# A change to a kernel

A Trainium2 kernel in Tile. Each change is traced through the code before it is run; then its result is given, and at the end why.

## The inputs

From the reference program:

~~~python
D_MODEL = 1024
BATCH = 1
SEQ = 1024
DEPTH = 2
HEAD_DIM = 64
A_Q_HEADS = 4
A_KV_HEADS = 2
A_RADIUS = 128
B_WIDTH = 256
SHORT_CONV = 3
C_HEADS = 4
C_Q_RANK = 256
C_KV_RANK = 128
C_NOPE_DIM = 64
C_ROPE_DIM = 32
C_V_DIM = 64
C_Q_BLOCK = 128
ROPE_THETA = 10000.0
D_HEADS = 4
D_PATTERNS = ((128, 1), (512, 4), (2048, 16))
REL_BUCKETS = 32
REL_MAX_DISTANCE = 1024
N_BIAS_HEADS = A_Q_HEADS + D_HEADS * len(D_PATTERNS)
MIX_WIDTH = A_Q_HEADS * HEAD_DIM + B_WIDTH + C_HEADS * C_V_DIM + D_HEADS * HEAD_DIM
IN_SPLITS = (A_Q_HEADS * HEAD_DIM, A_KV_HEADS * HEAD_DIM, A_KV_HEADS * HEAD_DIM,
             B_WIDTH, B_WIDTH, B_WIDTH,
             C_Q_RANK, C_KV_RANK, C_ROPE_DIM) + (D_HEADS * HEAD_DIM,) * (3 * len(D_PATTERNS))
IN_WIDTH = sum(IN_SPLITS)
D_FF = ((8 * D_MODEL // 3 + 127) // 128) * 128
FFN_CONV = 3
EPS = 1e-6
NEG = -1e30
kernel_name = 'hybrid_parallel_mixer_encoder'
_drawn_inputs = setup_inputs
def setup_inputs(seed: int = 0) -> dict:
    key = jax.random.key(seed)
    ks = jax.random.split(key, 18)
    f32 = jnp.float32
    def nrm(k, shape, scale):
        return jax.random.normal(k, shape, f32) * scale
    L = DEPTH
    return {
        'x': nrm(ks[0], (BATCH, SEQ, D_MODEL), 1.0),
        'c': nrm(ks[1], (BATCH, D_MODEL), 1.0),
        'positions': jnp.tile(jnp.arange(SEQ, dtype=jnp.int32)[None, :], (BATCH, 1)),
        'rel_bias': nrm(ks[2], (REL_BUCKETS, N_BIAS_HEADS), 0.5),
        'w_mod': nrm(ks[3], (L, D_MODEL, 6 * D_MODEL), 0.5 * D_MODEL ** -0.5),
        'b_mod': nrm(ks[4], (L, 6 * D_MODEL), 0.01),
        'norm_g': 1.0 + nrm(ks[5], (L, 4, D_MODEL), 0.1),
        'w_in': nrm(ks[6], (L, D_MODEL, IN_WIDTH), D_MODEL ** -0.5),
        'a_sink': nrm(ks[7], (L, A_Q_HEADS), 0.5),
        'b_conv': nrm(ks[8], (L, SHORT_CONV, B_WIDTH), SHORT_CONV ** -0.5),
        'c_norm_q': 1.0 + nrm(ks[9], (L, C_Q_RANK), 0.1),
        'c_norm_kv': 1.0 + nrm(ks[10], (L, C_KV_RANK), 0.1),
        'c_w_uq': nrm(ks[11], (L, C_Q_RANK, C_HEADS * (C_NOPE_DIM + C_ROPE_DIM)), C_Q_RANK ** -0.5),
        'c_w_ukv': nrm(ks[12], (L, C_KV_RANK, C_HEADS * (C_NOPE_DIM + C_V_DIM)), C_KV_RANK ** -0.5),
        'w_out': nrm(ks[13], (L, MIX_WIDTH, D_MODEL), MIX_WIDTH ** -0.5),
        'w_up': nrm(ks[14], (L, D_MODEL, 2 * D_FF), D_MODEL ** -0.5),
        'ffn_conv': nrm(ks[15], (L, FFN_CONV, 2 * D_FF), FFN_CONV ** -0.5),
        'w_down': nrm(ks[16], (L, D_FF, D_MODEL), D_FF ** -0.5),
    }
def setup_inputs(seed=0):
    import zlib
    import numpy as np
    out = dict(_drawn_inputs(seed))
    spreads = {}
    factors = {'a_sink': 200.0, 'c_norm_q': 8.0, 'c_norm_kv': 4.906, 'rel_bias': 4.291}
    for name, (base, spread) in spreads.items():
        noise = np.random.default_rng([zlib.crc32(name.encode()), seed]).standard_normal(out[name].shape)
        drawn = base * np.exp(spread * noise) if base else spread * noise
        out[name] = __import__('jax').numpy.asarray(drawn.astype(out[name].dtype))
    for name, factor in factors.items():
        out[name] = (out[name] * factor).astype(out[name].dtype)
    return out
~~~

## The kernel

This version passes the check below. Parts that the changes do not touch are left out, as marked.

~~~python
import math
from contextlib import ExitStack
from itertools import cycle
import numpy as np
import concourse.bass as bass
import concourse.tile as tile
from concourse import mybir
F32 = mybir.dt.float32
F32R = mybir.dt.float32r
I32 = mybir.dt.int32
AF = mybir.ActivationFunctionType
ALU = mybir.AluOpType
AX = mybir.AxisListType
PSUM = bass.MemoryType.PSUM
DRAM = bass.MemoryType.DRAM
DEPTH = 2
D = 1024
S = 1024
KT = 8
DFF = 2816
FT = DFF // 128
EPS = 1e-6
NEG = -1e30
THRESHOLDS = (15, 27, 50, 91, 166, 305, 559)
_P = {}
# ... lines 26 to 30 left out
PW = _o
OH_LEN = (511, 383, 511, 255)
OH_ZERO = (255, 191, 255, 127)
OH_STRIDE = (1, 1, 4, 8)
OH_RADIUS = (128, 64, 64, 128)
OH_STEP = (1, 1, 1, 2)
OH_OFF = (0, 511, 894, 1405)
OH_W = 1660
BIAS_W = (384, 256, 384, 128)
TILES_IN = {"ak": [256], "aq": [0, 128], "cq": [1280, 1408], "ckv": [1536],
# ... lines 41 to 45 left out
ORDER_IN = [(n, i) for n in ("ak", "aq", "dk0", "dq0", "dk1", "dq1", "dk2", "dq2", "bc", "bh", "bb", "cq", "ckv")
            for i in range(len(TILES_IN[n]))]
IDX_IN = {k: j for j, k in enumerate(ORDER_IN)}
def _columns(name, i):
    c = np.arange(TILES_IN[name][i], TILES_IN[name][i] + 128)
    if name == "aq":
        c = np.concatenate([np.arange(64 * i, 64 * i + 64), np.arange(64 * i + 128, 64 * i + 192)])
    return c
def _bucket(rel):
    n = abs(rel)
    b = n if n < 8 else 8 + sum(n >= t for t in THRESHOLDS)
    return b + (16 if rel > 0 else 0)
def _one_hot():
    oh = np.zeros((33, OH_W), np.float32)
    for off, ln, zero, st, rad, step in zip(OH_OFF, OH_LEN, OH_ZERO, OH_STRIDE, OH_RADIUS, OH_STEP):
        for u in range(ln):
            rel = zero - u
            oh[_bucket(rel * st) if abs(rel) <= rad and rel % step == 0 else 32, off + u] = 1.0
    return oh
class Trunk:
    def __init__(self, ctx, tc, a, dbg=None):
        self.ctx, self.tc, self.nc, self.a, self.dbg = ctx, tc, tc.nc, a, dbg or {}
        self.last = None
    def pool(self, name, bufs=1, **kw):
        return self.ctx.enter_context(self.tc.tile_pool(name=name, bufs=bufs, **kw))
    def dump(self, name, ap, idx=None):
        if name in self.dbg:
            t = self.dbg[name]
            self.nc.sync.dma_start(t if idx is None else t[idx], ap)
    def tmp(self, tag):
        return self.t4.tile([128, 1026], F32, name=f"t{tag}", tag=f"t{tag}")[:, :1024]
    def small(self, w=32, dt=F32):
        return self.sm.tile([128, w], dt, name="sm", tag="sm")
    def split(self, hi, lo, src, eng=None):
        self.nc.scalar.activation(hi, src, AF.Copy)
        (eng or self.nc.gpsimd).tensor_sub(lo, src, hi.bitcast(F32))
    def weight(self, src, n=1024, pool=None, tags=("wh", "wl"), eng=None):
        nc = self.nc
        raw = self.raw.tile([128, 1024], F32, name="raw", tag="raw")
        nc.sync.dma_start(raw[:, :n], src)
        wh = (pool or self.w).tile([128, 1024], F32R, name=tags[0], tag=tags[0])
        wl = (pool or self.w).tile([128, 1024], F32R, name=tags[1], tag=tags[1])
        self.split(wh[:, :n], wl[:, :n], raw[:, :n], eng)
        return wh, wl
    def gather(self, src, q, op):
        nc, f = self.nc, q // 32
        t = self.tmp("b")
        nc.vector.transpose(t[:, :q], src)
        r = self.small()
        nc.vector.tensor_reduce(r[:, :f], t[:, :q].rearrange("p (f i) -> p f i", i=32), axis=AX.X, op=op)
        b = self.small()
        nc.vector.tensor_copy(b[0:64, :f], r[64:128, :f])
        nc.vector.tensor_tensor(r[0:64, :f], r[0:64, :f], b[0:64, :f], op=op)
        nc.vector.tensor_copy(b[0:32, :f], r[32:64, :f])
        nc.vector.tensor_tensor(r[0:32, :f], r[0:32, :f], b[0:32, :f], op=op)
        return r
    def replicate(self, r, f):
        self.nc.vector.tensor_copy(r[32:64, :f], r[0:32, :f])
        self.nc.vector.tensor_copy(r[64:128, :f], r[0:64, :f])
    def spread(self, dst, r, f):
        n = dst.shape[0]
        self.nc.vector.transpose(dst.rearrange("p (f i) -> p f i", i=32),
                                 r.unsqueeze(2).broadcast_to([n, f, 32]))
    def rsqrt_mean(self, r, f, n):
        nc = self.nc
        q, y, z = self.small(), self.small(), self.small()
        q, y, z = q[0:32, :f], y[0:32, :f], z[0:32, :f]
        nc.vector.tensor_scalar(q, r[0:32, :f], 1.0 / n, EPS, op0=ALU.mult, op1=ALU.add)
        nc.vector.tensor_scalar(y.bitcast(I32), q.bitcast(I32), 1, None, op0=ALU.logical_shift_right)
        nc.vector.tensor_scalar(y.bitcast(I32), y.bitcast(I32), -1, 0x5F3759DF, op0=ALU.mult, op1=ALU.add)
        for i in range(3):
            nc.vector.tensor_mul(z, y, y)
            nc.vector.tensor_mul(z, z, q)
            nc.vector.tensor_scalar(z, z, -0.5, 1.5, op0=ALU.mult, op1=ALU.add)
            nc.vector.tensor_mul(r[0:32, :f] if i == 2 else y, y, z)
# ... lines 121 to 135 left out
    def setup(self):
        nc, a = self.nc, self.a
        c = self.const
        self.par = c.tile([128, PW], F32, name="par")
        nc.sync.dma_start(self.par, a["par"])
        self.ones = c.tile([128, 1], F32, name="ones")
        nc.vector.memset(self.ones, 1.0)
        self.cact = c.tile([128, KT], F32, name="cact")
        nc.scalar.activation(self.cact, self.par[:, _P["c"]:_P["c"] + KT], AF.Silu)
        self.mod = c.tile([128, DEPTH * 48], F32, name="mod")
        self.gm = c.tile([128, DEPTH * 32], F32, name="gm")
    def open_h(self, name):
        self.hctx = ExitStack()
        p = self.hctx.enter_context(self.tc.tile_pool(name=name, bufs=1, side="right"))
        order = (6, 7, 0, 1, 2, 3, 4, 5)
        t = {k: (p.tile([128, S], F32R, name=f"hh{k}"), p.tile([128, S], F32R, name=f"hl{k}")) for k in order}
        self.hh, self.hl = [t[k][0] for k in range(KT)], [t[k][1] for k in range(KT)]
    def tables(self):
        nc, a, tc = self.nc, self.a, self.tc
        c = self.const
        self.ident = c.tile([128, 128], F32, name="ident")
        nc.sync.dma_start(self.ident, a["ident"])
        self.csk = c.tile([128, 8, 32], F32, name="csk")
        with tc.tile_pool(name="tab", bufs=1) as p:
            oh = p.tile([33, OH_W], F32, name="oh")
            nc.sync.dma_start(oh, a["onehot"])
            tb = p.tile([33, 16], F32, name="tb")
            nc.vector.memset(tb, NEG)
            nc.sync.dma_start(tb[0:32], a["rel_bias"])
            row = p.tile([16, OH_W], F32, name="row")
            for i in range(0, OH_W, 512):
                e = min(OH_W, i + 512)
                ps = self.psc.tile([128, 512], F32, name="pm", tag="psc")
# ... lines 169 to 175 left out
            pi = p.tile([128, 8], I32, name="pi")
            nc.sync.dma_start(pi, a["positions"])
            pf = p.tile([128, 8], F32, name="pf")
            nc.vector.tensor_copy(pf, pi)
            fr = p.tile([128, 16], F32, name="fr")
            nc.sync.dma_start(fr, a["freq"])
            tl = lambda n: p.tile([128, 128], F32, name=n)
# ... lines 183 to 186 left out
            magic = 12582912.0
            def nearest(dst, src, scale):
                nc.vector.tensor_scalar(dst, src, scale, magic, op0=ALU.mult, op1=ALU.add)
                nc.vector.tensor_scalar(dst, dst, magic, None, op0=ALU.subtract)
            def fma(dst, x, s, y):
                nc.vector.scalar_tensor_tensor(dst, x, s, y, op0=ALU.mult, op1=ALU.add)
# ... lines 193 to 216 left out
            tbl = p.tile([128, 8, 64], F32, name="tbl")
# ... lines 218 to 223 left out
            for i in range(2):
                ps = self.psc.tile([128, 512], F32, name="pm", tag="psc")
                for j in range(4):
                    nc.tensor.transpose(ps[0:64, 128 * j:128 * j + 128], tbl[:, 4 * i + j, :], self.ident)
                cs = p.tile([64, 512], F32, name="cs", tag="cs")
                nc.vector.tensor_copy(cs, ps[0:64, :])
                nc.sync.dma_start(self.csd[:, 512 * i:512 * i + 512], cs)
    def mod_chunk(self, l, j):
        nc = self.nc
        ps = self.psc.tile([128, 512], F32, name="pm", tag="psc")
        for u in range(2):
            acc = self.mc.tile([128, 512], F32, name="mc", tag="mc")
            for k in range(KT):
                w = self.mr.tile([128, 512], F32, name="mr", tag="mr")
                at = 1024 * j + 512 * u
                nc.sync.dma_start(w, self.a["w_mod"][l, 128 * k:128 * k + 128, at:at + 512])
                s = self.cact[:, k:k + 1]
                if k == 0:
                    nc.vector.tensor_scalar(acc, w, s, None, op0=ALU.mult)
                else:
                    nc.vector.scalar_tensor_tensor(acc, w, s, acc, op0=ALU.mult, op1=ALU.add)
            for t in range(4):
                nc.tensor.matmul(ps[:, 4 * u + t:4 * u + t + 1], acc[:, 128 * t:128 * t + 128], self.ones,
                                 start=True, stop=True)
        o = l * 48 + j * 8
        nc.vector.tensor_add(self.mod[:, o:o + 8], ps[:, 0:8], self.par[:, _P["bmod"] + o:_P["bmod"] + o + 8])
        g = {1: 0, 2: 1, 4: 2, 5: 3}.get(j)
        if g is not None:
            gm = self.gm[:, l * 32 + g * 8:l * 32 + g * 8 + 8]
            ng = self.par[:, _P["ng"] + l * 32 + g * 8:_P["ng"] + l * 32 + g * 8 + 8]
            if j in (1, 4):
                nc.vector.scalar_tensor_tensor(gm, self.mod[:, o:o + 8], 1.0, ng, op0=ALU.add, op1=ALU.mult)
            else:
                nc.vector.tensor_mul(gm, self.mod[:, o:o + 8], ng)
    def col(self, l, g, k):
        return self.gm[:, l * 32 + g * 8 + k:l * 32 + g * 8 + k + 1]
    def shift(self, l, j, k):
        return self.mod[:, l * 48 + j * 8 + k:l * 48 + j * 8 + k + 1]
    def modulated(self, src, l, g, j, half):
        nc = self.nc
        hs = slice(512 * half, 512 * half + 512)
        rs = self.rstd(src, hs, D)
        for k in range(KT):
            t = self.tmp("abc"[k % 3])[:, :512]
            nc.vector.scalar_tensor_tensor(t, src[k][:, hs], self.col(l, g, k), rs, op0=ALU.mult, op1=ALU.mult)
            nc.scalar.activation(self.hh[k][:, hs], t, AF.Identity, bias=self.shift(l, j, k))
            nc.vector.scalar_tensor_tensor(self.hl[k][:, hs], t, self.shift(l, j, k),
                                           self.hh[k][:, hs].bitcast(F32), op0=ALU.add, op1=ALU.subtract)
    def residual(self, y, l, g, half, xsrc):
        nc = self.nc
        hs = slice(512 * half, 512 * half + 512)
        rs = self.rstd(y, hs, D)
        for k in range(KT):
            x = self.raw.tile([128, 1024], F32, name="raw", tag="raw")[:, :512]
            nc.sync.dma_start(x, xsrc[128 * k:128 * k + 128, hs])
            nc.vector.scalar_tensor_tensor(y[k][:, hs], y[k][:, hs], self.col(l, g, k), rs,
                                           op0=ALU.mult, op1=ALU.mult)
            nc.gpsimd.tensor_add(y[k][:, hs], y[k][:, hs], x)
    def mm3(self, ps, wh, wl, xh, xl, first, last):
        nc = self.nc
        nc.tensor.matmul(ps, wh, xh, start=first, stop=False, skip_group_check=True)
        nc.tensor.matmul(ps, wh, xl, start=False, stop=False, skip_group_check=True)
        return nc.tensor.matmul(ps, wl, xh, start=False, stop=last, skip_group_check=True)
    def project(self, l, name, i):
        wh, wl = self.weight(self.a["w_in"][l, IDX_IN[(name, i)]])
        for half in range(2):
            ps = self.pj.tile([128, 512], F32, name="pj", tag="pj")
            hs = slice(512 * half, 512 * half + 512)
            for k in range(KT):
                ks = slice(128 * k, 128 * k + 128)
                self.mm3(ps, wh[:, ks], wl[:, ks], self.hh[k][:, hs], self.hl[k][:, hs], k == 0, k == KT - 1)
            yield half, ps
    def perm(self, ap, r):
        return ap.rearrange("p (r l) -> p l r", r=r) if r > 1 else ap.unsqueeze(2)
    def heads_k(self, l, name, i, r=1):
        nc = self.nc
        ks = [self.kp.tile([128, S], F32R, name="ks", tag="ks") for _ in range(2)]
        for half, ps in self.project(l, name, i):
# ... lines 302 to 310 left out
    def heads_q(self, l, name, i, r=1):
        nc = self.nc
        qh = [self.qp.tile([128, S], F32R, name="qh", tag="qh") for _ in range(2)]
        ql = self.qlp.tile([128, S], F32R, name="ql", tag="ql")
        for half, ps in self.project(l, name, i):
# ... lines 316 to 323 left out
        return [(qh[h], ql[64 * h:64 * h + 64]) for h in range(2)]
    def tokens(self, ap, tt, r):
        if r == 1:
            return ap[:, 128 * tt:128 * tt + 128]
        n = 8 // r
        return ap.rearrange("p (l r) -> p r l", r=r)[:, tt // n, 128 * (tt % n):128 * (tt % n) + 128]
    def new_v(self):
        v = self.vp.tile([128, 8, 384], F32, name="v", tag="v")
        self.nc.gpsimd.memset(v[:].rearrange("p t (h c) -> p t h c", h=4)[:, :, :, 64:96], 1.0)
        return v
    def put_v(self, v, tt, ps, n):
        dst = v[:, tt, 0:6 * n // 4].rearrange("p (h c) -> p h c", c=96)[:, :, 0:64]
        self.nc.scalar.activation(dst, ps.rearrange("p (h c) -> p h c", c=64), AF.Copy)
    def values(self, l, src, n, r=1, extra=None):
# ... lines 338 to 341 left out
        for tt in range(8):
            ps = self.pj.tile([128, 512], F32, name="pj", tag="pj")
# ... lines 344 to 354 left out
    def bias_tile(self, row, kind):
        nc = self.nc
        b = self.bp.tile([128, 384], F32, name="bias", tag="bias")
        x = self.brep[kind][row % 4, 0:1, 127:128]
        w = BIAS_W[kind]
        nc.sync.dma_start(b[:, :w], bass.AP(tensor=x.tensor, offset=x.offset, ap=[[OH_LEN[kind] - 1, 128], [1, w]]))
        return b
    def behind(self):
        return self.tc.issue_after(self.last.ins) if self.last is not None else ExitStack()
    def scores(self, ps, ks, kt, q, q0, q1, first=True):
        nc = self.nc
        qh, ql = q
        b = ql.start_partition()
        c = slice(128 * kt, 128 * kt + 128)
        with self.behind():
            nc.tensor.matmul(ps, ks[:, c], qh[:, q0:q1], start=first, stop=False, skip_group_check=True)
        self.last = nc.tensor.matmul(ps, ks[b:b + 64, c], ql[:, q0:q1], start=False, stop=True, skip_group_check=True)
    def weigh(self, o, v, h, pieces, s, n, scale=1.0):
        nc = self.nc
        seen = set()
        for at in range(0, n, 512):
            w = min(512, n - at)
            nc.scalar.activation(s[:, at:at + w], s[:, at:at + w], AF.Exp, scale=scale)
            for c0, k, tt, off in pieces:
                if at <= off < at + w:
                    nc.tensor.matmul(o[0:96, c0:c0 + k], v[:, tt, 96 * h:96 * h + 96], s[:, off:off + k],
                                     start=c0 // 512 not in seen, stop=False, skip_group_check=True)
                    seen.add(c0 // 512)
    def denominators(self, o, q, nat=lambda x: x, out=lambda x: x):
        t = self.tmp("n")
        self.nc.vector.transpose(out(t[0:32, :q]), nat(o[64:96, :q]))
        return t[0:32, :q].rearrange("p (f i) -> p f i", i=32)[:, :, 0]
    def normalise(self, dst, src, q, b, den):
        nc, f = self.nc, q // 32
        r = self.small()
        nc.vector.reciprocal(r[0:32, :f], den)
        nc.vector.tensor_copy(r[32:64, :f], r[0:32, :f])
        if b:
            nc.vector.tensor_copy(r[64:128, :f], r[0:64, :f])
        t = self.tmp("n")
        self.spread(t[b:b + 64, :q], r[b:b + 64, :f], f)
        if dst is None:
            dst = t[b:b + 64, :q]
        nc.vector.tensor_mul(dst, src, t[b:b + 64, :q])
        return dst
    def store_mix(self, row, ap):
        self.nc.sync.dma_start(self.mixd[row:row + 64, :], ap)
    def attend_a(self, l, h, ks, q, v, bias):
        nc = self.nc
        o = self.po.tile([128, 1024], F32, name="po", tag="po")
        es = self.small()
        for half in range(2):
            self.half_a(l, h, half, ks, q, v, bias, o, es)
        den = self.denominators(o, 1024)
        nc.vector.tensor_add(es[0:32, :32], es[0:32, :32], den)
        self.store_mix(64 * h, self.normalise(None, o[0:64], 1024, 0, es[0:32, :32]))
    def half_a(self, l, h, half, ks, q, v, bias, o, es):
        nc = self.nc
        base = 512 * half
        s = next(self.sp).tile([128, 2048], F32, name="s", tag="s")
        pieces, cover = [], {0: [], 1: [], 2: []}
        for j in range(8):
            w0 = 128 * (j - 1)
            q0, q1 = max(base, w0), min(base + 512, w0 + 384)
            if q1 <= q0:
                continue
            n = q1 - q0
            ps = self.psc.tile([128, 512], F32, name="psc", tag="psc")
            self.scores(ps[:, :n], ks, j, q, q0, q1)
            off = 512 * (j % 3) + q0 - base
            nc.vector.scalar_tensor_tensor(s[:, off:off + n], ps[:, :n], 0.125, bias[:, q0 - w0:q1 - w0],
                                           op0=ALU.mult, op1=ALU.add)
            pieces.append((q0, n, j, off))
            cover[j % 3].append((q0 - base, q1 - base))
        for slot, c in cover.items():
            at = 0
            for x0, x1 in sorted(c) + [(512, 512)]:
                if x0 > at:
                    nc.gpsimd.memset(s[:, 512 * slot + at:512 * slot + x0], NEG)
                at = x1
        mx = self.tmp("a")[:, :512]
        nc.vector.tensor_max(mx, s[:, 0:512], s[:, 512:1024])
        nc.vector.tensor_max(mx, mx, s[:, 1024:1536])
        r = self.gather(mx, 512, ALU.max)
        sink = self.par[:, _P["sink"] + 4 * l + h:_P["sink"] + 4 * l + h + 1]
        nc.vector.tensor_scalar(r[0:32, :16], r[0:32, :16], sink[0:32], None, op0=ALU.max)
        self.replicate(r, 16)
        m = self.tmp("c")[:, :512]
        self.spread(m, r[:, :16], 16)
        s3 = s[:, 0:1536].rearrange("p (s q) -> p s q", s=3)
        nc.vector.tensor_sub(s3, s3, m.unsqueeze(1).broadcast_to([128, 3, 512]))
        nc.scalar.activation(es[0:32, 16 * half:16 * half + 16], r[0:32, :16], AF.Exp, scale=-1.0, bias=sink[0:32])
        self.weigh(o, v, h // 2, pieces, s, 1536)
    def group_a(self, l):
        nc = self.nc
        ks = self.heads_k(l, "ak", 0)
        qs = self.heads_q(l, "aq", 0)
        self.kr = self.cp.tile([128, 8, 32], F32, name="kr", tag="kr")
        v = self.values(l, self.a["w_av"][l], 128, extra=(self.kr, 32))
        for i in range(2):
            if i:
                qs = self.heads_q(l, "aq", 1)
            for j in range(2):
                h = 2 * j + i
                bias = self.bias_tile(h, 0)
                self.attend_a(l, h, ks[j], qs[j], v, bias)
    def scores_d(self, p, h, ks, q):
        nc = self.nc
        s = next(self.sp).tile([128, 2048], F32, name="s", tag="s")
        bias = self.bias_tile(4 + 4 * p + h, 1 + p)
        pieces = []
        def put(off, ps, n, bc0, reps=1):
            if reps == 1:
                nc.vector.scalar_tensor_tensor(s[:, off:off + n], ps[:, :n], 0.125, bias[:, bc0:bc0 + n],
                                               op0=ALU.mult, op1=ALU.add)
            else:
                w = n // reps
                v3 = lambda x: x.rearrange("p (a b) -> p a b", a=reps)
                nc.vector.scalar_tensor_tensor(v3(s[:, off:off + n]), v3(ps[:, :n]), 0.125,
                                               bias[:, bc0:bc0 + w].unsqueeze(1).broadcast_to([128, reps, w]),
                                               op0=ALU.mult, op1=ALU.add)
        if p == 0:
            for j in range(8):
                w0 = 128 * j - 64
                q0, q1 = max(0, w0), min(S, w0 + 256)
                ps = self.psc.tile([128, 512], F32, name="psc", tag="psc")
                self.scores(ps[:, :q1 - q0], ks, j, q, q0, q1)
                off = 1024 * (j % 2)
                put(off + q0, ps, q1 - q0, q0 - w0)
                for a, b in ((q0, min(q1, 512)), (max(q0, 512), q1)):
                    if b > a:
                        pieces.append((a, b - a, j, off + a))
            nc.gpsimd.memset(s[:, 960:1024], NEG)
            nc.gpsimd.memset(s[:, 1024:1088], NEG)
        elif p == 1:
            for kt in range(2):
                for i in range(0, 4, 2):
                    ps = self.psc.tile([128, 512], F32, name="psc", tag="psc")
                    for u in range(2):
                        r = i + u
                        self.scores(ps[:, 256 * u:256 * u + 256], ks, 2 * r + kt, q, 256 * r, 256 * r + 256,
                                    first=u == 0)
                        pieces.append((256 * r, 256, 2 * r + kt, 1024 * kt + 256 * r))
                    put(1024 * kt + 256 * i, ps, 512, 128 - 128 * kt, 2)
        else:
            for i in range(0, 8, 4):
                ps = self.psc.tile([128, 512], F32, name="psc", tag="psc")
                for u in range(4):
                    j = i + u
                    self.scores(ps[:, 128 * u:128 * u + 128], ks, j, q, 128 * j, 128 * j + 128, first=u == 0)
                    pieces.append((128 * j, 128, j, 128 * j))
                put(128 * i, ps, 512, 0, 4)
        return s, pieces
    def attend_d(self, l, p, h, ks, q, v):
# ... lines 509 to 522 left out
        new = self.dmp.tile([128, 32], F32, name="dm", tag=f"dm{h}")
# ... lines 524 to 530 left out
        o = self.po.tile([128, 1024], F32, name="po", tag="po")
        self.weigh(o, v, h, pieces, s, 1024 * slots)
        b = 64 * (h % 2)
        if h % 2 == 0 and p == 0:
            self.dacc[h // 2] = self.ap.tile([128, S], F32, name="dacc", tag=f"dacc{h // 2}")
        acc = self.dacc[h // 2][b:b + 64]
        den = self.denominators(o, 1024, nat, v3)
        if p == 0:
            self.dden[h] = self.dmp.tile([32, 32], F32, name="dden", tag=f"dden{h}")
# ... lines 540 to 555 left out
    def group_d(self, l, p):
        r = (1, 4, 8)[p]
        ks = self.heads_k(l, f"dk{p}", 0, r)
        qs = self.heads_q(l, f"dq{p}", 0, r)
        v = self.values(l, self.a["w_dv"][l, p], 256, r)
        for i in range(2):
            if i:
                ks = self.heads_k(l, f"dk{p}", 1, r)
                qs = self.heads_q(l, f"dq{p}", 1, r)
            for j in range(2):
                self.attend_d(l, p, 2 * i + j, ks[j], qs[j], v)
    def group_b(self, l):
        nc = self.nc
        for i in range(2):
            cw = lambda t: self.par[:, _P["bconv"] + l * 6 + t * 2 + i:_P["bconv"] + l * 6 + t * 2 + i + 1]
            c = self.kp.tile([128, 1026], F32, name="u", tag="ks")
            t = self.kp.tile([128, 1026], F32, name="u", tag="ks")
            for half, ps in self.project(l, "bc", i):
                nc.scalar.activation(c[:, 512 * half:512 * half + 512], ps, AF.Copy)
            nc.gpsimd.memset(t[:, 0:1], 0.0)
            nc.gpsimd.memset(t[:, 1025:1026], 0.0)
            for half, ps in self.project(l, "bh", i):
                nc.vector.tensor_mul(t[:, 1 + 512 * half:513 + 512 * half], c[:, 512 * half:512 * half + 512], ps)
            o = self.kp.tile([128, 1026], F32, name="u", tag="ks")[:, :1024]
            self.conv3(o, t, cw)
            for half, ps in self.project(l, "bb", i):
                hs = slice(512 * half, 512 * half + 512)
                nc.vector.tensor_mul(o[:, hs], o[:, hs], ps)
            nc.sync.dma_start(self.mixd[256 + 128 * i:384 + 128 * i, :], o)
    def conv3(self, o, t, cw):
        nc = self.nc
        nc.vector.tensor_scalar(o, t[:, 0:1024], cw(0), None, op0=ALU.mult)
        for i in (1, 2):
            nc.vector.scalar_tensor_tensor(o, t[:, i:i + 1024], cw(i), o, op0=ALU.mult, op1=ALU.add)
    def latent_projections(self, l):
        out = {}
        for name, n in (("ckv", 1), ("cq", 2)):
            out[name] = []
            for i in range(n):
                pool, tag = (self.kp, "ks") if name == "ckv" else (self.lr, "lat")
                x = pool.tile([128, S], F32, name="lat", tag=tag)
                for half, ps in self.project(l, name, i):
                    self.nc.scalar.activation(x[:, 512 * half:512 * half + 512], ps, AF.Copy)
                out[name].append(x)
        return out
    def latents(self, l, raws):
        nc = self.nc
        out = {}
        for name, n, g in (("ckv", 1, _P["cnkv"] + l), ("cq", 2, _P["cnq"] + 2 * l)):
            raw = raws[name]
            hi = [self.lp.tile([128, S], F32R, name=f"{name}h{i}") for i in range(n)]
            lo = [self.lp.tile([128, S], F32R, name=f"{name}l{i}") for i in range(n)]
            for half in range(2):
                hs = slice(512 * half, 512 * half + 512)
                rs = self.rstd(raw, hs, 128 * n)
                for i in range(n):
                    nc.vector.scalar_tensor_tensor(raw[i][:, hs], raw[i][:, hs], self.par[:, g + i:g + i + 1], rs,
                                                   op0=ALU.mult, op1=ALU.mult)
                    self.split(hi[i][:, hs], lo[i][:, hs], raw[i][:, hs])
            out[name] = (hi, lo)
        return out
    def key_rope(self):
        nc = self.nc
        kr, kt = self.kr, self.lp.tile([128, 8, 32], F32, name="krt")
        t = self.lp.tile([128, 8, 16], F32, name="krm", tag="krm")
        cos, sin = self.csk[:, :, 0:16], self.csk[:, :, 16:32]
        nc.vector.tensor_mul(kt[:, :, 0:16], kr[:, :, 0:16], cos)
        nc.vector.tensor_mul(t, kr[:, :, 16:32], sin)
        nc.vector.tensor_sub(kt[:, :, 0:16], kt[:, :, 0:16], t)
        nc.vector.tensor_mul(kt[:, :, 16:32], kr[:, :, 16:32], cos)
        t = self.lp.tile([128, 8, 16], F32, name="krm", tag="krm")
        nc.vector.tensor_mul(t, kr[:, :, 0:16], sin)
        nc.vector.tensor_add(kt[:, :, 16:32], kt[:, :, 16:32], t)
        krh = self.lp.tile([128, S], F32R, name="krh")
        krl = self.lp.tile([128, S], F32R, name="krl")
        for i in range(2):
            ps = self.psc.tile([128, 512], F32, name="pm", tag="psc")
            for j in range(4):
                nc.tensor.transpose(ps[0:32, 128 * j:128 * j + 128], kt[:, 4 * i + j, :], self.ident)
            hs = slice(512 * i, 512 * i + 512)
            nc.scalar.activation(krh[64:96, hs], ps[0:32, :], AF.Copy)
            nc.vector.tensor_sub(krl[64:96, hs], ps[0:32, :], krh[64:96, hs].bitcast(F32))
        return krh, krl
    def group_c(self, l, raw):
        nc = self.nc
        lat = self.latents(l, raw)
        (qnh, qnl), (kvh, kvl) = lat["cq"], lat["ckv"]
        kvh, kvl = kvh[0], kvl[0]
        krh, krl = self.key_rope()
        uqh, uql = self.weight(self.a["w_uq"][l])
        ukh, ukl = self.weight(self.a["w_ukv"][l], 512)
        v = self.new_v()
        for tt in range(8):
            ts = slice(128 * tt, 128 * tt + 128)
            ps = self.pj.tile([128, 512], F32, name="pj", tag="pj")
            nc.tensor.matmul(ps[:, :256], kvh[:, ts], ukh[:, 256:512], start=True, stop=False)
            nc.tensor.matmul(ps[:, :256], kvh[:, ts], ukl[:, 256:512], start=False, stop=False)
            nc.tensor.matmul(ps[:, :256], kvl[:, ts], ukh[:, 256:512], start=False, stop=True)
            self.put_v(v, tt, ps[:, :256], 256)
        for h in range(4):
            if h % 2 == 0:
                kh = [self.kp.tile([128, S], F32R, name="ks", tag="ks") for _ in range(2)]
                kl = [self.kp.tile([128, S], F32R, name="ks", tag="ks") for _ in range(2)]
                for half in range(2):
                    hs = slice(512 * half, 512 * half + 512)
                    ps = self.pj.tile([128, 512], F32, name="pj", tag="pj")
                    cs = slice(64 * h, 64 * h + 128)
                    self.mm3(ps, ukh[:, cs], ukl[:, cs], kvh[:, hs], kvl[:, hs], True, True)
                    for j in range(2):
                        src = ps[64 * j:64 * j + 64]
                        nc.scalar.activation(kh[j][0:64, hs], src, AF.Copy)
                        nc.vector.tensor_sub(kl[j][0:64, hs], src, kh[j][0:64, hs].bitcast(F32))
                for j in range(2):
                    nc.gpsimd.tensor_copy(kh[j][64:96, :], krh[64:96, :])
                    nc.gpsimd.tensor_copy(kl[j][64:96, :], krl[64:96, :])
            qh = self.qp.tile([128, S], F32R, name="qh", tag="qh")
            ql = self.qlp.tile([128, S], F32R, name="ql", tag="ql")
            for half in range(2):
                hs = slice(512 * half, 512 * half + 512)
                ps = self.pj.tile([128, 512], F32, name="pj", tag="pj")
                for k in range(2):
                    cs = slice(512 * k + 128 * h, 512 * k + 128 * h + 128)
                    self.mm3(ps, uqh[:, cs], uql[:, cs], qnh[k][:, hs], qnl[k][:, hs], k == 0, k == 1)
                nc.scalar.activation(qh[0:64, hs], ps[0:64], AF.Copy)
                nc.vector.tensor_sub(ql[0:64, hs], ps[0:64], qh[0:64, hs].bitcast(F32))
                t, u = self.tmp("c"), self.tmp("n")
                nc.vector.tensor_mul(t[64:96, :512], ps[64:96], self.cs[64:96, hs])
                nc.vector.tensor_mul(u[64:96, :512], ps[96:128], self.cs[96:128, hs])
                nc.gpsimd.tensor_add(t[64:96, :512], t[64:96, :512], u[64:96, :512])
                self.split(qh[64:96, hs], ql[64:96, hs], t[64:96, :512])
            o = self.po.tile([128, 1024], F32, name="po", tag="po")
            for quarter in range(4):
                self.attend_c(l, h, quarter, kh[h % 2], kl[h % 2], qh, ql, v, o)
            self.store_mix(512 + 64 * h, self.normalise(None, o[0:64], 1024, 0, self.denominators(o, 1024)))
    def attend_c(self, l, h, quarter, kh, kl, qh, ql, v, o):
        nc = self.nc
        q0 = 256 * quarter
        qs = slice(q0, q0 + 256)
        s = next(self.sp).tile([128, 2048], F32, name="s", tag="s")
        pieces = []
        for i in range(4):
            ps = self.psc.tile([128, 512], F32, name="psc", tag="psc")
            for u in range(2):
                kt = 2 * i + u
                ts = slice(128 * kt, 128 * kt + 128)
                with self.behind():
                    self.last = self.mm3(ps[:, 256 * u:256 * u + 256], kh[0:96, ts], kl[0:96, ts], qh[0:96, qs],
                                         ql[0:96, qs], u == 0, True)
                pieces.append((q0, 256, kt, 256 * kt))
            nc.scalar.activation(s[:, 512 * i:512 * i + 512], ps, AF.Copy)
        mx = self.tmp("a")
        nc.vector.tensor_max(mx, s[:, 0:1024], s[:, 1024:2048])
        nc.vector.tensor_max(mx[:, :512], mx[:, 0:512], mx[:, 512:1024])
        nc.vector.tensor_max(mx[:, :256], mx[:, 0:256], mx[:, 256:512])
        r = self.gather(mx[:, :256], 256, ALU.max)
        self.replicate(r, 8)
        m = self.tmp("c")[:, :256]
        self.spread(m, r[:, :8], 8)
        for i in range(2):
            s3 = s[:, 1024 * i:1024 * i + 1024].rearrange("p (s q) -> p s q", s=4)
            nc.vector.tensor_sub(s3, s3, m.unsqueeze(1).broadcast_to([128, 4, 256]))
        self.weigh(o, v, h, pieces, s, 2048, 96.0 ** -0.5)
    def mixer(self, l):
        tc, nc = self.tc, self.nc
        with ExitStack() as e:
            p = lambda n, b: e.enter_context(tc.tile_pool(name=f"{n}{l}", bufs=b))
            sp, self.cp = p("sp", 4), p("cp", 1)
            self.sp = cycle([sp])
            self.vp, self.kp, self.qp, self.qlp = p("vp", 1), p("kp", 4), p("qp", 2), p("qlp", 1)
            with ExitStack() as e2:
                p2 = lambda n, b: e2.enter_context(tc.tile_pool(name=f"{n}{l}", bufs=b))
                self.bp, self.ap, self.dmp = p2("bp", 1), p2("ap", 1), p2("dmp", 2)
                self.dm, self.dacc, self.dden = {}, {}, {}
                self.group_a(l)
                for i in range(3):
                    if l == 0:
                        self.mod_chunk(0, (2, 4, 3)[i])
                    self.group_d(l, i)
                self.group_b(l)
            with tc.tile_pool(name=f"lr{l}", bufs=2) as self.lr:
                raw = self.latent_projections(l)
                self.hctx.close()
                with tc.tile_pool(name=f"lp{l}", bufs=1, side="right") as self.lp, ExitStack() as e3:
                    sq = e3.enter_context(tc.tile_pool(name=f"sq{l}", bufs=2, side="right"))
                    self.sp = cycle([sp, sq, sp])
                    self.cs = self.lp.tile([128, S], F32, name="cs")
                    nc.sync.dma_start(self.cs[64:128, :], self.csd)
                    self.group_c(l, raw)
    def project_out(self, l, y):
        nc = self.nc
        with self.tc.tile_pool(name=f"wo{l}", bufs=1) as wo:
            ws = [self.weight(self.a["w_out"][l, m], pool=wo if m < 7 else None,
                              tags=(f"oh{m}", f"ol{m}") if m < 7 else ("wh", "wl")) for m in range(8)]
            for k in range(KT):
                raw = self.raw.tile([128, 1024], F32, name="raw", tag="raw")
                nc.sync.dma_start(raw, self.mixd[128 * k:128 * k + 128, :])
                for half in range(2):
                    hs = slice(512 * half, 512 * half + 512)
                    self.split(self.hh[k][:, hs], self.hl[k][:, hs], raw[:, hs], nc.vector)
            for half in range(2):
                hs = slice(512 * half, 512 * half + 512)
                for m in range(8):
                    ps = self.pj.tile([128, 512], F32, name="pj", tag="pj")
                    for k in range(KT):
                        ks = slice(128 * k, 128 * k + 128)
                        self.mm3(ps, ws[m][0][:, ks], ws[m][1][:, ks], self.hh[k][:, hs], self.hl[k][:, hs],
                                 k == 0, k == KT - 1)
                    nc.scalar.activation(y[m][:, hs], ps, AF.Copy)
    def ffn(self, l, y):
        nc = self.nc
        with ExitStack() as e:
            p = lambda n, b: e.enter_context(self.tc.tile_pool(name=f"{n}{l}", bufs=b))
            fw, fa = p("fw", 4), p("fa", 3)
            def up_weights(m):
                return self.weight(self.a["w_up"][l, m], pool=fw, tags=("uh", "ul"))
            def up(w, u, half):
                ps = self.pj.tile([128, 512], F32, name="pj", tag="pj")
                hs = slice(512 * half, 512 * half + 512)
                for k in range(KT):
                    ks = slice(128 * k, 128 * k + 128)
                    self.mm3(ps, w[0][:, ks], w[1][:, ks], self.hh[k][:, hs], self.hl[k][:, hs], k == 0, k == KT - 1)
                nc.scalar.activation(u[:, 1 + 512 * half:513 + 512 * half], ps, AF.Copy)
            def gated(t):
                ws = [up_weights(m) for m in (t, FT + t)]
                us = []
                for i in range(2):
                    u = self.t4.tile([128, 1026], F32, name=f"u{i}", tag="t" + "cn"[i])
# ... lines 783 to 796 left out
                ah = fa.tile([128, S], F32R, name="ah", tag="ah")
                al = fa.tile([128, S], F32R, name="al", tag="al")
                self.split(ah[:], al[:], cv[0][:])
                return ah, al
            def down(c, acts, wd):
                for half in range(2):
                    hs = slice(512 * half, 512 * half + 512)
                    for m in range(8):
                        ms = slice(128 * m, 128 * m + 128)
                        ps = self.psc.tile([128, 512], F32, name="psc", tag="psc")
# ... lines 807 to 823 left out
    def background(self, l, j):
        if l == 0 and j == 0:
            self.mod_chunk(0, 5)
        elif l + 1 < DEPTH and j < 7:
            self.mod_chunk(l + 1, (1, 0, 2, 4, 3, 5)[j - 1])
    def run(self):
        nc, tc, a = self.nc, self.tc, self.a
        self.const = self.pool("const")
        self.raw, self.w = self.pool("raw", 2), self.pool("w", 2)
        self.t4, self.sm, self.mc, self.mr = (self.pool(n, b) for n, b in (("t4", 1), ("sm", 8), ("mc", 1), ("mr", 2)))
        self.pj, self.psc = self.pool("pj", 2, space=PSUM), self.pool("psc", 2, space=PSUM)
        self.po = self.pool("po", 2, space=PSUM)
        dram = self.pool("dram", 1, space=DRAM)
        self.mixd = dram.tile([D, S], F32, name="mixd")
        self.xd = dram.tile([D, S], F32, name="xd")
        self.brow = dram.tile([16, OH_W], F32, name="brow")
        self.csd = dram.tile([64, S], F32, name="csd")
        self.brep = [dram.tile([4, 128, n], F32, name=f"brep{i}") for i, n in enumerate(OH_LEN)]
        self.setup()
        xsrc = a["x"]
        def residuals(name):
            ctx = ExitStack()
            p = ctx.enter_context(tc.tile_pool(name=name, bufs=1))
            return ctx, [p.tile([128, S], F32, name=f"y{k}") for k in range(KT)]
        ctx, y = residuals("yin")
# ... lines 849 to 895 left out
    def packed(w):
        return w.reshape(KT, 128, -1).transpose(1, 0, 2).reshape(128, -1)
# ... lines 898 to 921 left out
def build(tc, aps, dbg=None):
    with ExitStack() as ctx:
        Trunk(ctx, tc, aps, dbg).run()
def kernel(**inputs):
# ... lines 926 to 930 left out
    for n, v in arrays.items():
        aps[n] = nc.dram_tensor(f"in_{n}_dram", v.shape, mybir.dt.from_np(v.dtype), kind="ExternalInput").ap()
        feed[f"in_{n}_dram"] = v
    aps["out"] = nc.dram_tensor("out_0_dram", (D, S), F32, kind="ExternalOutput").ap()
# ... lines 935 to 939 left out
~~~

## The check

Each version is built for the chip and then run in the instruction-level simulator with its race detector on. The run must end, and the outputs must be finite and agree with the reference within bounds. A version can fail by a data race, a semaphore race, a deadlock, NaN or inf, wrong values, a read of memory that it has not written, or a refusal by the build. The simulator fills memory that was never written with NaN and refuses most reads of bytes that still belong to an earlier tile. Tile gives a tile its slot at its first write; tiles of one tag take their slots in the order in which the code first writes them, while other ready work may be reordered; a deadlock over slots is found when the kernel is built.

## Change 1, to the kernel above

~~~diff
--- before.py
+++ after.py
@@ -411,7 +411,7 @@
     def half_a(self, l, h, half, ks, q, v, bias, o, es):
         nc = self.nc
         base = 512 * half
-        s = next(self.sp).tile([128, 2048], F32, name="s", tag="s")
+        s = self.sp.tile([128, 2048], F32, name="s", tag="s")
         pieces, cover = [], {0: [], 1: [], 2: []}
         for j in range(8):
             w0 = 128 * (j - 1)
@@ -460,7 +460,7 @@
                 self.attend_a(l, h, ks[j], qs[j], v, bias)
     def scores_d(self, p, h, ks, q):
         nc = self.nc
-        s = next(self.sp).tile([128, 2048], F32, name="s", tag="s")
+        s = self.sp.tile([128, 2048], F32, name="s", tag="s")
         bias = self.bias_tile(4 + 4 * p + h, 1 + p)
         pieces = []
         def put(off, ps, n, bc0, reps=1):
@@ -587,22 +587,16 @@
         nc.vector.tensor_scalar(o, t[:, 0:1024], cw(0), None, op0=ALU.mult)
         for i in (1, 2):
             nc.vector.scalar_tensor_tensor(o, t[:, i:i + 1024], cw(i), o, op0=ALU.mult, op1=ALU.add)
-    def latent_projections(self, l):
-        out = {}
-        for name, n in (("ckv", 1), ("cq", 2)):
-            out[name] = []
-            for i in range(n):
-                pool, tag = (self.kp, "ks") if name == "ckv" else (self.lr, "lat")
-                x = pool.tile([128, S], F32, name="lat", tag=tag)
-                for half, ps in self.project(l, name, i):
-                    self.nc.scalar.activation(x[:, 512 * half:512 * half + 512], ps, AF.Copy)
-                out[name].append(x)
-        return out
-    def latents(self, l, raws):
+    def latents(self, l):
         nc = self.nc
         out = {}
         for name, n, g in (("ckv", 1, _P["cnkv"] + l), ("cq", 2, _P["cnq"] + 2 * l)):
-            raw = raws[name]
+            raw = []
+            for i in range(n):
+                x = self.lr.tile([128, S], F32, name=f"{name}r{i}")
+                for half, ps in self.project(l, name, i):
+                    nc.scalar.activation(x[:, 512 * half:512 * half + 512], ps, AF.Copy)
+                raw.append(x)
             hi = [self.lp.tile([128, S], F32R, name=f"{name}h{i}") for i in range(n)]
             lo = [self.lp.tile([128, S], F32R, name=f"{name}l{i}") for i in range(n)]
             for half in range(2):
@@ -617,17 +611,19 @@
     def key_rope(self):
         nc = self.nc
         kr, kt = self.kr, self.lp.tile([128, 8, 32], F32, name="krt")
-        t = self.lp.tile([128, 8, 16], F32, name="krm", tag="krm")
+        t = self.lr.tile([128, 8, 16], F32, name="krm")
         cos, sin = self.csk[:, :, 0:16], self.csk[:, :, 16:32]
         nc.vector.tensor_mul(kt[:, :, 0:16], kr[:, :, 0:16], cos)
         nc.vector.tensor_mul(t, kr[:, :, 16:32], sin)
         nc.vector.tensor_sub(kt[:, :, 0:16], kt[:, :, 0:16], t)
         nc.vector.tensor_mul(kt[:, :, 16:32], kr[:, :, 16:32], cos)
-        t = self.lp.tile([128, 8, 16], F32, name="krm", tag="krm")
         nc.vector.tensor_mul(t, kr[:, :, 0:16], sin)
         nc.vector.tensor_add(kt[:, :, 16:32], kt[:, :, 16:32], t)
-        krh = self.lp.tile([128, S], F32R, name="krh")
-        krl = self.lp.tile([128, S], F32R, name="krl")
+        return kt
+    def key_rows(self, kt):
+        nc = self.nc
+        krh = self.cq.tile([128, S], F32R, name="krh")
+        krl = self.cq.tile([128, S], F32R, name="krl")
         for i in range(2):
             ps = self.psc.tile([128, 512], F32, name="pm", tag="psc")
             for j in range(4):
@@ -636,14 +632,48 @@
             nc.scalar.activation(krh[64:96, hs], ps[0:32, :], AF.Copy)
             nc.vector.tensor_sub(krl[64:96, hs], ps[0:32, :], krh[64:96, hs].bitcast(F32))
         return krh, krl
-    def group_c(self, l, raw):
-        nc = self.nc
-        lat = self.latents(l, raw)
+    def group_c(self, l, lat, kt):
+        nc = self.nc
         (qnh, qnl), (kvh, kvl) = lat["cq"], lat["ckv"]
         kvh, kvl = kvh[0], kvl[0]
-        krh, krl = self.key_rope()
+        ukh, ukl = self.weight(self.a["w_ukv"][l], 512)
         uqh, uql = self.weight(self.a["w_uq"][l])
-        ukh, ukl = self.weight(self.a["w_ukv"][l], 512)
+        krh, krl = self.key_rows(kt)
+        def keys(i):
+            kh = [self.ck.tile([128, S], F32R, name="kh", tag="kh") for _ in range(2)]
+            kl = [self.ck.tile([128, S], F32R, name="kl", tag="kl") for _ in range(2)]
+            for half in range(2):
+                hs = slice(512 * half, 512 * half + 512)
+                ps = self.pj.tile([128, 512], F32, name="pj", tag="pj")
+                cs = slice(128 * i, 128 * i + 128)
+                self.mm3(ps, ukh[:, cs], ukl[:, cs], kvh[:, hs], kvl[:, hs], True, True)
+                for j in range(2):
+                    src = ps[64 * j:64 * j + 64]
+                    nc.scalar.activation(kh[j][0:64, hs], src, AF.Copy)
+                    nc.vector.tensor_sub(kl[j][0:64, hs], src, kh[j][0:64, hs].bitcast(F32))
+            for j in range(2):
+                nc.gpsimd.tensor_copy(kh[j][64:96, :], krh[64:96, :])
+                nc.gpsimd.tensor_copy(kl[j][64:96, :], krl[64:96, :])
+            return list(zip(kh, kl))
+        def queries(h):
+            qh = self.qp.tile([128, S], F32R, name="qh", tag="qh")
+            ql = self.cq.tile([128, S], F32R, name="qlc", tag="qlc", bufs=2)
+            for half in range(2):
+                hs = slice(512 * half, 512 * half + 512)
+                ps = self.pj.tile([128, 512], F32, name="pj", tag="pj")
+                for k in range(2):
+                    cs = slice(512 * k + 128 * h, 512 * k + 128 * h + 128)
+                    self.mm3(ps, uqh[:, cs], uql[:, cs], qnh[k][:, hs], qnl[k][:, hs], k == 0, k == 1)
+                nc.scalar.activation(qh[0:64, hs], ps[0:64], AF.Copy)
+                nc.vector.tensor_sub(ql[0:64, hs], ps[0:64], qh[0:64, hs].bitcast(F32))
+                t = self.cq.tile([128, 512], F32, name="rt", tag="rt")
+                u = self.cq.tile([128, 512], F32, name="ru", tag="ru")
+                nc.vector.tensor_mul(t[64:96], ps[64:96], self.cs[64:96, hs])
+                nc.vector.tensor_mul(u[64:96], ps[96:128], self.cs[96:128, hs])
+                nc.gpsimd.tensor_add(t[64:96], t[64:96], u[64:96])
+                self.split(qh[64:96, hs], ql[64:96, hs], t[64:96])
+            return qh, ql
+        ks, qs = keys(0), queries(0)
         v = self.new_v()
         for tt in range(8):
             ts = slice(128 * tt, 128 * tt + 128)
@@ -653,45 +683,20 @@
             nc.tensor.matmul(ps[:, :256], kvl[:, ts], ukh[:, 256:512], start=False, stop=True)
             self.put_v(v, tt, ps[:, :256], 256)
         for h in range(4):
-            if h % 2 == 0:
-                kh = [self.kp.tile([128, S], F32R, name="ks", tag="ks") for _ in range(2)]
-                kl = [self.kp.tile([128, S], F32R, name="ks", tag="ks") for _ in range(2)]
-                for half in range(2):
-                    hs = slice(512 * half, 512 * half + 512)
-                    ps = self.pj.tile([128, 512], F32, name="pj", tag="pj")
-                    cs = slice(64 * h, 64 * h + 128)
-                    self.mm3(ps, ukh[:, cs], ukl[:, cs], kvh[:, hs], kvl[:, hs], True, True)
-                    for j in range(2):
-                        src = ps[64 * j:64 * j + 64]
-                        nc.scalar.activation(kh[j][0:64, hs], src, AF.Copy)
-                        nc.vector.tensor_sub(kl[j][0:64, hs], src, kh[j][0:64, hs].bitcast(F32))
-                for j in range(2):
-                    nc.gpsimd.tensor_copy(kh[j][64:96, :], krh[64:96, :])
-                    nc.gpsimd.tensor_copy(kl[j][64:96, :], krl[64:96, :])
-            qh = self.qp.tile([128, S], F32R, name="qh", tag="qh")
-            ql = self.qlp.tile([128, S], F32R, name="ql", tag="ql")
-            for half in range(2):
-                hs = slice(512 * half, 512 * half + 512)
-                ps = self.pj.tile([128, 512], F32, name="pj", tag="pj")
-                for k in range(2):
-                    cs = slice(512 * k + 128 * h, 512 * k + 128 * h + 128)
-                    self.mm3(ps, uqh[:, cs], uql[:, cs], qnh[k][:, hs], qnl[k][:, hs], k == 0, k == 1)
-                nc.scalar.activation(qh[0:64, hs], ps[0:64], AF.Copy)
-                nc.vector.tensor_sub(ql[0:64, hs], ps[0:64], qh[0:64, hs].bitcast(F32))
-                t, u = self.tmp("c"), self.tmp("n")
-                nc.vector.tensor_mul(t[64:96, :512], ps[64:96], self.cs[64:96, hs])
-                nc.vector.tensor_mul(u[64:96, :512], ps[96:128], self.cs[96:128, hs])
-                nc.gpsimd.tensor_add(t[64:96, :512], t[64:96, :512], u[64:96, :512])
-                self.split(qh[64:96, hs], ql[64:96, hs], t[64:96, :512])
+            (kh, kl), (qh, ql) = ks[h % 2], qs
+            if h == 1:
+                ks = keys(1)
+            if h < 3:
+                qs = queries(h + 1)
             o = self.po.tile([128, 1024], F32, name="po", tag="po")
             for quarter in range(4):
-                self.attend_c(l, h, quarter, kh[h % 2], kl[h % 2], qh, ql, v, o)
+                self.attend_c(l, h, quarter, kh, kl, qh, ql, v, o)
             self.store_mix(512 + 64 * h, self.normalise(None, o[0:64], 1024, 0, self.denominators(o, 1024)))
     def attend_c(self, l, h, quarter, kh, kl, qh, ql, v, o):
         nc = self.nc
         q0 = 256 * quarter
         qs = slice(q0, q0 + 256)
-        s = next(self.sp).tile([128, 2048], F32, name="s", tag="s")
+        s = self.sp.tile([128, 2048], F32, name="s", tag="s")
         pieces = []
         for i in range(4):
             ps = self.psc.tile([128, 512], F32, name="psc", tag="psc")
@@ -718,29 +723,31 @@
     def mixer(self, l):
         tc, nc = self.tc, self.nc
         with ExitStack() as e:
-            p = lambda n, b: e.enter_context(tc.tile_pool(name=f"{n}{l}", bufs=b))
-            sp, self.cp = p("sp", 4), p("cp", 1)
-            self.sp = cycle([sp])
+            def p(n, b, ctx=e, **kw):
+                return ctx.enter_context(tc.tile_pool(name=f"{n}{l}", bufs=b, **kw))
+            self.cp = p("cp", 1)
             self.vp, self.kp, self.qp, self.qlp = p("vp", 1), p("kp", 4), p("qp", 2), p("qlp", 1)
             with ExitStack() as e2:
-                p2 = lambda n, b: e2.enter_context(tc.tile_pool(name=f"{n}{l}", bufs=b))
-                self.bp, self.ap, self.dmp = p2("bp", 1), p2("ap", 1), p2("dmp", 2)
+                self.bp, self.ap, self.dmp = p("bp", 1, e2), p("ap", 1, e2), p("dmp", 2, e2)
+                self.sp = p("sp", 4, e2)
                 self.dm, self.dacc, self.dden = {}, {}, {}
                 self.group_a(l)
                 for i in range(3):
                     if l == 0:
                         self.mod_chunk(0, (2, 4, 3)[i])
                     self.group_d(l, i)
+            self.lp = p("lp", 1)
+            with tc.tile_pool(name=f"lr{l}", bufs=1) as self.lr:
+                lat = self.latents(l)
+                kt = self.key_rope()
                 self.group_b(l)
-            with tc.tile_pool(name=f"lr{l}", bufs=2) as self.lr:
-                raw = self.latent_projections(l)
-                self.hctx.close()
-                with tc.tile_pool(name=f"lp{l}", bufs=1, side="right") as self.lp, ExitStack() as e3:
-                    sq = e3.enter_context(tc.tile_pool(name=f"sq{l}", bufs=2, side="right"))
-                    self.sp = cycle([sp, sq, sp])
-                    self.cs = self.lp.tile([128, S], F32, name="cs")
-                    nc.sync.dma_start(self.cs[64:128, :], self.csd)
-                    self.group_c(l, raw)
+            self.hctx.close()
+            with ExitStack() as e3:
+                self.cq, self.ck = p("cq", 1, e3, side="right"), p("ck", 4, e3, side="right")
+                self.sp = p("sc", 5, e3, side="right")
+                self.cs = self.cq.tile([128, S], F32, name="cs")
+                nc.sync.dma_start(self.cs[64:128, :], self.csd)
+                self.group_c(l, lat, kt)
     def project_out(self, l, y):
         nc = self.nc
         with self.tc.tile_pool(name=f"wo{l}", bufs=1) as wo:
~~~

### Trace

**Step 1. The hunks, in order.**
- `half_a`, `scores_d`, `attend_c`: `next(self.sp)` becomes `self.sp`; tag `s`, 8192 bytes per partition.
- `latent_projections` is removed. `latents` now projects into `self.lr` tiles `ckvr0`, `cqr0`, `cqr1` and writes hi/lo in `self.lp`.
- `key_rope`: one `krm` tile in `lr`, returns `kt`. `key_rows` is new: `krh`, `krl` in `self.cq`.
- `group_c`: closures `keys(i)` (pool `ck`, tags `kh`, `kl`) and `queries(h)` (`qp` tag `qh`; `cq` tags `qlc`, `rt`, `ru`); the weight order is swapped; keys and queries are issued one head ahead.
- `mixer`: `sp` moves inside `e2`; `lp` moves to the left side until `e` closes; `group_b` moves after `key_rope`; right-hand pools `cq`, `ck` (4 bufs) and `sc` (5 bufs) open after `self.hctx.close()`.

**Step 2. Is `self.sp` a pool wherever it is used?** `self.sp = p("sp", 4, e2)` precedes `group_a` and `group_d`, and `self.sp = p("sc", 5, e3, side="right")` precedes `group_c`. Between them `group_b`, `latents` and `key_rope` take no `s` tile in their printed bodies (`rstd` is left out). The three `next(...)` calls are all gone, so no pool is passed to `next`. Closed.

**Step 3. Latents and their reads.** `latents` reads `self.hh` and `self.hl` through `project`; it runs before `self.hctx.close()`, and so does the moved `group_b`. Each `x` is written in both halves before `rstd(raw, ...)`. The six hi/lo tiles are written for both halves and live in `lp`, which outlives `lr`. `raw` is read only inside `latents`, so closing `lr` afterwards loses nothing. `self.kr` comes from `cp`, filled by `values` in `group_a` (body left out) and unchanged.

**Step 4. Does reusing one `krm` break the rope?** The first `tensor_mul(t, kr[16:32], sin)` is read by `tensor_sub`; the second `tensor_mul(t, kr[0:16], sin)` overwrites it and `tensor_add` reads that. These are accesses to one tracked tile, so Tile orders write after read. `kt` gets both halves of columns before the transposes in `key_rows`. The values are the same as before.

**Step 5. Key indices and slots.** Formerly `cs = slice(64 * h, 64 * h + 128)` with h = 0, 2: columns 0 and 128. Now `128 * i` with i = 0, 1: the same. At h=0 `ks[0]` is taken; at h=1 `ks[1]` is unpacked before `ks = keys(1)`; h=2 and h=3 take the new pair. Tag `kh` receives 2 + 2 = 4 tiles against 4 buffers, and `kl` likewise, so no slot wait arises at all. Rows 0:64 come from PSUM and rows 64:96 from `krh`/`krl`, covering the 96 rows read.

**Step 6. Queries one head ahead: can slots deadlock?** `qh` and `qlc` have two buffers each. Head 0 holds slot 0, `queries(1)` takes slot 1, and `queries(2)` waits for head 0's matmuls, which precede it in the code. `rt` and `ru` have one buffer; each half's reads finish without needing a later tile. `wh`/`wl` have two buffers, holding `ukh` and `uqh` to the end of the loop, with no other `weight` call in `group_c`. No cycle appears. The per-tile `bufs=2` argument is a builder feature on which the Trainium skill does not say; no weight is put on it.

**Step 7. Operand rules.** `nc.gpsimd.tensor_add(t[64:96], ...)` uses SBUF only. The vector multiplies take one PSUM input each, `ps[64:96]` and `ps[96:128]`, with `self.cs`, whose rows 64:128 are loaded by DMA. The two-input SBUF operations start at partition 64 on both sides. Nothing is refused here.

**Step 8. Does everything live during `group_c` fit?** The growth is large: the right side held `lp` and `sq`, and now holds three larger pools. Pools open at that point, in bytes per partition:
- From `run`: `raw` 2·4096 = 8192; `w` 2·2·4096 = 16384; `t4` tags a, b, c, n at 4104 = 16416; `sm` 8·128 = 1024; `mc` 2048; `mr` 2·2048 = 4096. Sum 48160.
- From `mixer`, left: `cp` at least 1024 for `kr`; `vp` 8·384·4 = 12288; `kp` 4·4104 = 16416; `qp` 8192; `qlp` 4096; `lp` 6·4096 + 1024 = 25600. Sum 67616.
- Right: `cq` = `krh` 4096 + `krl` 4096 + `qlc` 8192 + `rt` 2048 + `ru` 2048 + `cs` 4096 = 24576; `ck` 2 tags·4·4096 = 32768; `sc` 5·8192 = 40960. Sum 98304.

Total 214080 without `const`. `const` adds `ident` 512, `csk` 1024, `mod` 384, `gm` 256, `cact` 32, `ones` 4: 2212. `par` has at least c 8, bmod 96, ng 64, sink 8, bconv 12, cnkv 2, cnq 4 = 194 columns, 776 bytes. The floor is 217068.

The Trainium skill's SBUF page gives 224 KiB active per partition less 16 KiB of DMA-descriptor scratch, about 208 KiB, or 212992 bytes. The floor is over by 4076 bytes, before padding and unseen `par` columns.

**Step 9. Can something in that sum be absent?** `lr`, `e2`'s pools and `hh`/`hl` are closed already and were not counted. `lp`, `kp`, `qlp` and `vp` belong to `e`, which closes after `group_c`. `ck` uses all its eight tiles. `sc` has 16 tiles through it, and its five buffers are real. `mc` and `mr` are global pools.

**Step 10. Is the method consistent with the passing code?** Before, during `group_c`: 48160 + 42016 + `sp` 32768 + `lr` 8192 + right `lp` (`cs` 4096, latents 24576, `krt` 1024, `krm` 512, `krh`/`krl` 8192 = 38400) + `sq` 16384 = 185920, well inside. `project_out` at its peak: 48160 + `wo` 14·4096 = 57344 + `hh`/`hl` 65536 + eight `y` tiles 32768 = 203808, plus about 3000 for `const`: inside 212992, with less room than one more `wo` pair (8192). That fits `m < 7` sending the eighth weight to `w`. The limit is not contradicted.

**Step 11. The other new phase.** During `latents` and `group_b`: 48160 + 67616 + `lr` 12800 + 65536 = 194112 plus `const`, which fits. Only the `group_c` phase overflows.

**Step 12. Weighing.** Dataflow, slots and operand rules close. The space sum for `cq`, `ck`, `sc` with the left-side `lp` exceeds the usable partition by some 4 KiB on every schedule, and would be met at build before any run. The remaining doubt is the exact size of the builder's reserve. The forecast is a refusal for lack of SBUF space.

Verdict before the run: the build refuses it (chance of passing: 20 in 100).

### Result

The version was refused by the build.

~~~text
ValueError: Not enough space for pool "sc0" with 40 kb per partition, max_allocated=0 in MemoryType.SB. There was 34.59375 kb per partition left
  Pool allocated at kernel.py:727
  line 943, in kernel: build(tc, aps)
  line 930, in build: with ExitStack() as ctx:
~~~

## Trying a fix

Step 8 found this fault. The message's `sc0` of 40 kb is its `sc` of 5·8192 bytes in layer 0, and 34.59375 kb is what was left. Four buffers need 32 kb. A repair must save at least 5.40625 kb; cutting the count set by `p("sc", 5, e3, side="right")` keeps every other part.

~~~diff
--- before.py
+++ after.py
@@ -745,5 +745,5 @@
             with ExitStack() as e3:
                 self.cq, self.ck = p("cq", 1, e3, side="right"), p("ck", 4, e3, side="right")
-                self.sp = p("sc", 5, e3, side="right")
+                self.sp = p("sc", 4, e3, side="right")
                 self.cs = self.cq.tile([128, S], F32, name="cs")
                 nc.sync.dma_start(self.cs[64:128, :], self.csd)
~~~

Four buffers take 32 kb of the 34.59375 kb, leaving 2.59375 kb, and `group_c` opens no further pool. Layer 1 opens the same printed pools, so `sc1` likely fits too. A fifth `s` tile waits for an earlier quarter's `weigh`, whose matmuls need no later `s`, so no slot cycle appears. The remaining risk is a second fault, hidden until now by the refusal, in the reused right-hand space or in the queries issued one head ahead. Chance of passing: 80 in 100.

The patched version passed the check.

The pass confirms that four `s` buffers fit in both layers and that no further fault showed in the simulator, though the patched version was not run on a chip. The patch cures the fault, giving up the fifth buffer. Another place to mend is `kp`: `group_c` no longer takes a tile from it, yet its 16416 bytes stay open under `e`.

## Why change 1 failed

A pool needs room for all its buffers, tag by tag, beside every pool open with it. The message shows the build applying that rule, and the Trainium skill's SBUF page gives the limit.

Before the change, `attend_c` drew on six `s` buffers, yet all fitted: keys took the slots of `kp`, which `ck` now duplicates while `kp` stays open.

On a chip. The build refuses this version, so no program exists and nothing reaches a chip.

The trace in hindsight. The forecast was right. Step 8 decided it by summing the pools open in `group_c`, and step 9, which rules out that a counted pool is closed, holds too. The message's shortfall is 5536 bytes against the 4076 of step 8, which gave a floor that left out padding and unseen `par` columns.

One phrase of step 8 is loose: of the "three larger pools", `cq` at 24576 bytes and `ck` at 32768 are each smaller than the old right-hand `lp` at 38400, though the right side as a whole did grow. Step 6 is wrong that `ukh` and `uqh` are held to the end of the loop: `keys(1)` at h=1 and `queries(3)` at h=2 use them last. Its conclusion stands, since `group_c` calls `weight` no more.

Step 12's doubt about the reserve is narrowed, not settled: the message names no total, and it agrees with a limit of 212992 if 1460 bytes are unprinted. Step 2 leaned on `rstd` and step 3 on `values`, whose bodies are left out in whole or in part, and step 6 set aside the per-tile `bufs=2`. The patched version keeps those lines and passed the check.

To carry over. When a change opens a pool, enlarges one or keeps one open longer, add up in bytes every pool alive at each opening, global ones included, with each tag's largest tile times its buffers, against the usable partition.
